# A change to a kernel

A Trainium2 kernel in raw Bass. Each change is traced through the code before it is run; then its result is given, and at the end why.

## The inputs

From the reference program:

~~~python
D_MODEL = 1024
BATCH = 1
SEQ = 256
DEPTH = 2
N_META = 16
N_A_LAYERS = DEPTH // 2
N_B_LAYERS = DEPTH - N_A_LAYERS
CONV_W = 3
N_HEADS = 8
QK_NOPE_DIM = 128
QK_ROPE_DIM = 64
V_DIM = 128
Q_RANK = 384
KV_RANK = 256
ROPE_THETA = 10000.0
Q_BLOCK = 128
N_GROUPS = 8
EXPERTS_PER_GROUP = 8
N_EXPERTS = N_GROUPS * EXPERTS_PER_GROUP
TOP_K_IN_GROUP = 2
D_EXPERT = 256
EXPERT_BLOCK = 128
NORM_EPS = 1e-6
MIX_WIDTH = 2 * D_MODEL
HEAD_DIM = 128
HGRN_WIDTH = MIX_WIDTH // 2
NSA_WIDTH = MIX_WIDTH - HGRN_WIDTH
HGRN_HEADS = HGRN_WIDTH // HEAD_DIM
NSA_HEADS = NSA_WIDTH // HEAD_DIM
NSA_KV_GROUPS = 2
NSA_HEADS_PER_GROUP = NSA_HEADS // NSA_KV_GROUPS
KV_WIDTH = NSA_KV_GROUPS * HEAD_DIM
N_BRANCHES = 3
HGRN_CHUNK = 64
CMP_BLOCK = 32
CMP_STRIDE = 16
SEL_BLOCK = 64
N_SELECT = 16
WINDOW = 512
ROPE_THETA_2 = 500000.0
ROT_DIM = HEAD_DIM // 4
FORCE_SCORE = 1e4
IN_COLS = sum(IN_SPLITS)
_drawn_inputs = setup_inputs
def setup_inputs(seed=0):
    out = dict(first_inputs(seed))
    for name, value in second_inputs(seed + 1).items():
        if name != "x":
            out[name + "_2"] = value
    return out
def setup_inputs(seed=0):
    import zlib
    import numpy as np
    out = dict(_drawn_inputs(seed))
    spreads = {}
    factors = {'kv_norm_g': 6.676,
     'ckv_norm_g': 6.503,
     'cq_norm_g': 8.0,
     'cmp_pos_k_2': 8.0,
     'cmp_b1_k_2': 64.0,
     'cmp_b1_v_2': 8.0}
    for name, (base, spread) in spreads.items():
        noise = np.random.default_rng([zlib.crc32(name.encode()), seed]).standard_normal(out[name].shape)
        drawn = base * np.exp(spread * noise) if base else spread * noise
        out[name] = __import__('jax').numpy.asarray(drawn.astype(out[name].dtype))
    for name, factor in factors.items():
        out[name] = (out[name] * factor).astype(out[name].dtype)
    return out
~~~

## The kernel

This version passes the check below. Parts that the changes do not touch are left out, as marked.

~~~python
from contextlib import ExitStack
import concourse.bass as bass
from concourse import mybir
F32 = mybir.dt.float32
F32R = mybir.dt.float32r
I32 = mybir.dt.int32
U32 = mybir.dt.uint32
ALU = mybir.AluOpType
ACT = mybir.ActivationFunctionType
AX = mybir.AxisListType.X
P = 128
D = 1024
DC = D // P
META = 16
SEQ = 256
T = META + SEQ
TT = 3
TP = TT * P
HEADS = 8
# ... lines 20 to 23 left out
G = 8
EG = 8
NE = G * EG
QUADS = NE // 4
# ... lines 28 to 30 left out
MLA_SCALE = 192.0 ** -0.5
NSA_SCALE = 128.0 ** -0.5
MASKED = -1e30
NCMP = 15
LEVELS = (64, 32, 16, 8, 4, 2)
CHUNK = 64
PAIRS = 2 * HEADS
# ... lines 38 to 42 left out
F_F, F_Q, F_NQ, F_KS, F_KW, F_KC, F_VC, F_HZ, F_NZ = 0, 8, 16, 24, 26, 28, 30, 32, 40
SPLITS = dict(hq=1024, hf=1024, hi=1024, hz=1024, nq=1024, kc=256, vc=256, ks=256, vs=256, kw=256, vw=256, ng=24, nz=1024)
def units_2():
    at, first = 0, {}
# ... lines 47 to 50 left out
    for name, kind, to in (("hf", "f", F_F), ("hq", "f", F_Q), ("hi", "v", 0), ("kc", "f", F_KC), ("vc", "f", F_VC),
                           ("ks", "f", F_KS), ("kw", "f", F_KW), ("nq", "f", F_NQ), ("vs", "v", 4), ("vw", "v", 5),
                           ("nz", "f", F_NZ), ("hz", "f", F_HZ)):
        for u in range(SPLITS[name] // 256):
            out.append((first[name] + 256 * u, kind, to + u * (2 if kind == "f" else 1)))
    return out, first["ng"]
COLUMNS_2, GATE_COLUMN = units_2()
UNITS_2 = [(kind, to) for _, kind, to in COLUMNS_2]
U_HF, U_HI, U_KC, U_VC, U_KS, U_KW, U_NQ, U_VS, U_VW, U_NZ, U_HZ = 0, 8, 12, 13, 14, 15, 16, 20, 21, 22, 26
FIRST = [("unit", u) for u in range(U_KC)]
JOBS = [[("unit", U_KC), ("unit", U_VC)],
        [("unit", U_KS)],
# ... lines 63 to 74 stand in the diff
    for what, n in MAKES:
        at += 2 if what == "unit" else 1
        out[what, n] = at
    return out, at
MADE, LAYER_TILES = tiles_2()
def fetched_2():
    at, out = 0, {}
    for what, n in MAKES:
        at += {"unit": 1, "c1": 2}.get(what, 0)
        out[what, n] = at
    return out, at
FETCHED, LAST_FETCHED = fetched_2()
def splits_2(layer):
    at = layer * L2_UNITS
    return [at + FETCHED[m] - 1 for m in MAKES if m[0] == "unit"] + [at + LAST_FETCHED + u for u in range(8)]
CONST = dict(ident=128, ones=128, upper=128, iota=(ROUNDS + 1) * SLOT, rounds=ROUNDS, revidx=8, valid=3,
             mask=P, cmask=2 * NCMP, cvalid=2 * NCMP, reset=SEQ, lev=7 * P,
             cosm=T, sinm=T, rotm=P, cosn=SEQ, sinn=SEQ, rotn=32, cosc=NCMP, sinc=NCMP)
# ... lines 93 to 97 left out
    at, out = 0, {}
# ... lines 99 to 107 left out
    def next(self, sem, k=1):
        self.seen[sem.name] = self.seen.get(sem.name, 0) + k
        self.eng.wait_ge(sem, self.seen[sem.name])
class Chain(Turns):
# ... lines 112 to 114 left out
    def link(self, ins, sem=None):
        sem = sem or self.sem
        ins.then_inc(sem, 1)
        self.next(sem)
def build(nc, h_in, consts_in, vecs_in, dense, experts, out):
    with ExitStack() as ctx:
# ... lines 121 to 140 left out
        arena, arena_parts = sb_both("arena", [P, ARENA], [P, (DC + 48 + 12) * SEQ])
        psum = ctx.enter_context(nc.psum_tensor("banks", [P, 8, 512], F32))
# ... lines 143 to 146 left out
        def V(name, of=vecs):
            a, n = VEC_AT[name]
            return of[:, a:a + n]
# ... lines 150 to 167 left out
        dve_chain, act_chain = sem("dve_chain"), sem("act_chain")
        cv_pe, cv_c, cv_y = sem("cv_pe"), sem("cv_c"), sem("cv_y")
        pr_done, pr_add = sem("pr_done"), sem("pr_add")
        MOE = ("landed0 landed1 landed2 landed3 landed4 landed5 used lg_done xr_done xr_ready dg_ready exp_done "
               "route_ready rank_done iter_ready st_ready stw_ready stw_done prep_done xs_ready sw_ready silu_done h_ready "
               "ht_done ht_ready dn_done ya_ready yd_ready cmb_done add_done").split()
        moe_sem = [{n: sem(f"m{layer}_{n}") for n in MOE} for layer in range(2)]
        ml = {n: sem(f"mla_{n}") for n in ("a_done a_copied kr_copied pj_done pj_copied krot_done kr_ready rot_done q_ready sc_done "
# ... lines 176 to 182 stand in the diff
        a = Place()
        cv_n, cv_yt = a(DC, T), a(DC, T)
        cv_csb, cv_z, cv_t = a(2, T), a(T + 2), a(T)
        a = Place()
        mo_n, mo_row = a(DC, TP), a(TT, D)
        mo_xs, mo_st, mo_stw, mo_sw = a(DC, P), a(TT, 4, SLOT), a(TT, 4, SLOT), a(TP)
        mo_silu, mo_h, mo_ht, mo_y = a(2 * P), a(2 * P), a(2, P), a(D)
        mo_rank, mo_w, mo_a, mo_tmp = a(TT, NE), a(TT, NE), a(TT, NE), a(TT, NE)
        r8 = [a(TT, 8) for _ in range(10)]
        r1 = [a(TT) for _ in range(10)]
# ... lines 193 to 197 left out
        ml_kn, ml_v, ml_qn = a(HEADS, T), a(TT, D), a(HEADS, T)
        ml_qr = a(HEADS // 2, T)
        ml_e, ml_pt = [a(3 * P + T), a(3 * P + T)], [a(2 * T), a(2 * T)]
        ml_st = [(a(TT), a(TT), a(TT)) for _ in range(2)]
        ml_o = a(HEADS, T)
        a = Place()
        b_at_0 = a.at
        b_n, b_p, b_v = a(DC, SEQ), a(48, SEQ), a(6, 2, SEQ)
        over = a.at
        b_g, b_k, b_b, b_ke, b_qe = (a(HEADS, SEQ) for _ in range(5))
        under = a.at
# ... lines 209 to 215 stand in the diff
        a = Place(b_at_0, arena_parts)
        n_parts, p_parts, v_parts = a(DC, SEQ), a(48, SEQ), a(12, SEQ)
        b_ns = [p_parts[:, F_F:F_F + DC, :], n_parts]
        b_ohs = [p_parts[:, F_Q:F_Q + HEADS, :], p_parts[:, F_HZ:F_HZ + HEADS, :]]
        b_ons = [v_parts[:, 0:HEADS, :], p_parts[:, F_NZ:F_NZ + HEADS, :]]
        a = Place(over)
        n_kp = [a(32, 2, NCMP), a(32, 2, NCMP)]
        assert a.at <= over + HEADS * SEQ
        a = Place(over)
        n_kc, n_vc, n_crt = a(2, NCMP), a(2, P), a(2, NCMP)
        a = Place(over + HEADS * SEQ)
        n_e = [a(2, 3 * P) for _ in range(2)]
        n_pt = [a(2, 4 * P) for _ in range(2)]
        n_st = [(a(4), a(4), a(4)) for _ in range(2)]
        n_cs, n_cmx, n_csum = a(2, HEADS * NCMP), a(2 * HEADS), a(2 * HEADS)
        assert a.at <= over + 3 * HEADS * SEQ
        def wide(v):
            return v.rearrange("p a b -> p (a b)")
        block = ctx.enter_context(nc.Block())
        @block.sync
        def _(sp):
            sp.dma_start(wide(hT[:, :, :]), h_in).then_inc(tokens_in, 16)
# ... lines 238 to 285 left out
            for layer in range(2):
                for what, n in MAKES:
# ... lines 288 to 292 left out
            for c in range(0, DC, 2):
                sp.wait_ge(b2["x_new"], 2 * DC + c + 2)
                sp.dma_start(out[:, c * SEQ:(c + 2) * SEQ], wide(x2[:, c:c + 2, :])).then_inc(stored, 16)
            sp.wait_ge(stored, 16 * DC // 2)
        @block.tensor
        def _(pe):
            t = Turns(pe)
            n_unit, n_res, n_tile, n_2, n_split = 0, 0, 0, 0, 0
# ... lines 301 to 428 left out
            def mla():
# ... lines 430 to 454 left out
                def tile(n=4):
                    nonlocal n_out
                    if n_out >= n:
                        pe.wait_ge(ml["pj_copied"], n_out - n + 1)
# ... lines 459 to 507 left out
                def scores(h):
                    if h >= 2:
                        pe.wait_ge(ml["e_done"], h - 1)
                        pe.wait_ge(ml["pj_copied"], 19 + h)
# ... lines 512 to 547 left out
            def layer2(layer):
                nonlocal n_tile
                first_tile = n_tile
                norm_sum(b_qe, DC, SEQ, 7)
                fresh = [True] * DC
                w = None
                def both(views, index):
                    return [x[index] for x in views]
# ... lines 556 to 559 left out
                def bank(only=None):
                    nonlocal n_tile
                    n_tile += 1
                    if only is None:
                        if n_tile > 4:
                            pe.wait_ge(b2["pj_copied"], n_tile - 4)
                        return (n_tile - 1 - first_tile) % 4
                    pe.wait_ge(b2["pj_copied"], n_tile - 1)
                    return only
                def tile(u, half, only=None):
# ... lines 570 to 573 left out
                    cut = slice(half * P, half * P + P)
                    for k in range(8):
                        normed_2(k)
                        every = (slice(None), k, slice(None))
                        if UNITS_2[u][0] == "v":
                            m = mm3(o, both(b_ns, (slice(None), k, cut)), both(w, every), k, 8)
                        else:
                            m = mm3(o, both(w, (slice(None), k, cut)), both(b_ns, every), k, 8)
                    m.then_inc(b2["pj_done"], 1)
                def make(what, n):
                    if what == "unit":
# ... lines 585 to 587 left out
                    if what == "rot":
                        pe.wait_ge(b2["pj_copied"], first_tile + MADE["unit", n])
                        src = b_p[0:32, UNITS_2[n][1]:UNITS_2[n][1] + 2, :]
                        m = mm(psum[0:32, bank(), :], C("rotn")[0:32, :], wide(src), 0, 1)
                    if what == "c1":
                        o = psum[:, bank(), 0:2 * NCMP]
                        t.next(b2["kp_ready"])
                        for part in range(2):
                            v = unit_2(16, P)
                            for k in range(16):
# ... lines 598 to 604 stand in the diff
                            for g in range(2):
                                m = mm(o[0:NCMP, g * P:g * P + P], n_c1[1][:, g, :], V(f"w2v{layer}"), 0, 1)
                    if what == "crot":
                        o = psum[0:32, bank(), 0:2 * NCMP]
                        pe.wait_ge(b2["pj_copied"], first_tile + MADE["c2", 0])
                        m = mm(o, C("rotn")[0:32, :], wide(n_kc[0:32]), 0, 1)
                    m.then_inc(b2["pj_done"], 1)
                for m in FIRST:
                    make(*m)
                wng = [x.rearrange("p (k n) -> p k n", k=8) for x in (wng_hi[:, :], V(f"wng{layer}", vecs_parts))]
                for i in range(2):
                    for k in range(8):
                        m = mm3(psum[:, 4, i * 24:i * 24 + 24], both(b_ns, (slice(None), k, slice(i * P, i * P + P))),
                                both(wng, (slice(None), k, slice(None))), k, 8)
                m.then_inc(b2["ng_done"], 1)
                t.next(b2["gate_ready"])
                for job in range(9):
                    for m in JOBS[job]:
                        make(*m)
                    for part in range(2):
                        heads = range(4 * part, 4 * part + 4)
                        if job:
                            pe.wait_ge(b2["lv_at"], 18 * layer + 2 * job - (part == 0 and job < 8))
                        if job < 8:
                            t.next(b2["lv_kq"])
                        keys, queries = (b_ke, b_qe) if job < 8 else (b_k, b_p[:, F_Q:F_Q + HEADS])
                        for h in heads:
                            if job == 7:
                                m = mm(flat[:, 2048 + h * P:2048 + h * P + P], b_ke[:, h, 0:P], b_qe[:, h, P:SEQ], 0, 1)
                                continue
# ... lines 635 to 638 left out
                make(*BEFORE_HEADS[0])
# ... lines 640 to 646 left out
                m.then_inc(b2["av_done"], 1)
                make(*BEFORE_HEADS[1])
                t.next(b2["osq"])
                for i in range(4):
                    m = mm(psum[:, 4 + i, :], C("ones"), b_d[:, i * 512:i * 512 + 512], 0, 1)
                m.then_inc(b2["osum"], 1)
                def scores(h):
                    if h >= 2:
                        pe.wait_ge(b2["e_done"], HEADS * layer + h - 1)
                    for br, keys in ((0, F_KS), (1, F_KW)):
                        k = b_p[:, keys + h // 4, :]
                        for i, at, n in ((0, 0, P), (1, P, SEQ)):
                            b = 2 * (h % 2) + br
                            mm(psum[:, b, at:at + n], b_p[:, F_NQ + h, i * P:i * P + P], k[:, 0:n], 0, 2)
                            m = pe.matmul(psum[:, b, at + n - P:at + n], C("ident"), C("mask"), start=False, stop=True)
                    m.then_inc(b2["sc_done"], 1)
                t.next(b2["rope_done"], 6)
                pe.wait_ge(b2["pj_copied"], n_tile)
                scores(0)
                scores(1)
                t.next(b2["crope_done"])
                t.next(b2["oroot"])
                for i in range(2):
                    for h in range(HEADS):
                        at = (i * HEADS + h) * NCMP
                        m = mm(psum[:, 6, at:at + NCMP], b_p[:, F_NQ + h, i * P:i * P + P], n_kc[:, h // 4, :], 0, 1)
                m.then_inc(b2["csc_done"], 1)
# ... lines 674 to 692 left out
                for h in range(HEADS):
# ... lines 694 to 712 left out
                    cut = slice(g * P, g * P + P)
# ... lines 714 to 720 left out
                for u in range(2, 4):
                    if u == 3:
                        t.next(b2["o_n"], HEADS)
                        pe.wait_ge(b2["pj_copied"], n_tile)
# ... lines 725 to 739 left out
        def _(act):
# ... lines 741 to 743 left out
            def norm_root(n, w, bank):
                t.next(nrm_sum)
                act.activation(root[:, 0:w], psum[:, bank, 0:w], ACT.Sqrt, scale=1.0 / n, bias=eps[:, :]).then_inc(nrm_root, 1)
            def copy(o, i):
                return act.activation(o, i, ACT.Copy)
            def conv():
# ... lines 750 to 754 left out
                for j in range(4):
                    for half in range(2):
                        act.wait_ge(cv_pe, 6 * j + 3 + half)
                        copy(cv_csb[:, half, :], psum[:, 3 * half + 1, 0:T]).then_inc(cv_c, 1)
            def moe(layer):
# ... lines 760 to 768 left out
                for n in range(2):
                    act.wait_ge(s["dg_ready"], n + 1)
                    act.activation(wide(r8[2 + 4 * n]), wide(r8[1 + 4 * n]), ACT.Exp).then_inc(s["exp_done"], 1)
                def tokens(n):
                    act.wait_ge(s["prep_done"], n)
                    copy(wide(mo_xs), flat[:, 0:D]).then_inc(s["xs_ready"], 1)
# ... lines 775 to 777 left out
                with act.Fori(0, n) as i:
                    act.wait_ge(s["used"], i * QU + 8)
                    act.activation(mo_silu[:, :], psum[:, 3, 0:256], ACT.Silu).then_inc(s["silu_done"], 1)
                    tokens(i + 2)
                    act.wait_ge(s["stw_done"], i + 2)
                    copy(mo_sw[:, :], psum[:, 2, 0:TP]).then_inc(s["sw_ready"], 1)
                    act.wait_ge(s["used"], i * QU + 10)
                    copy(mo_y[:, 0:512], psum[:, 4, :]).then_inc(s["ya_ready"], 1)
# ... lines 786 to 791 left out
            def mla():
                norm_root(D, T, 5)
                t.next(ml["a_done"])
                for i in range(2):
                    copy(ml_ckv[:, i, :], psum[:, i, 0:T])
                    square(ml_sq[:, i, :], psum[:, i, 0:T])
                t.next(ml["a_done"])
                copy(ml_kr[:, :], psum[:, 2, 0:T]).then_inc(ml["kr_copied"], 1)
                copy(ml_cq[:, 2, :], psum[:, 3, 0:T]).then_inc(ml["a_copied"], 1)
# ... lines 801 to 804 left out
                for i in range(2):
                    copy(ml_cq[:, i, :], psum[:, 4 + i, 0:T])
# ... lines 807 to 814 left out
                def copy_next(only=None):
# ... lines 816 to 818 left out
                    copy(o, psum[0:rows, n_out % 4 if only is None else only, 0:w]).then_inc(ml["pj_copied"], 1)
                    n_out += 1
                def exps(h):
                    _, least, total = ml_st[h % 2]
                    t.next(ml["mx_ready"])
                    for i in range(TT):
                        n, keys = min(P, T - i * P), min(T, i * P + P)
                        b, at, to_ = 2 * (h % 2) + i // 2, (0, P, 0)[i], (0, P, 3 * P)[i]
                        m = act.activation(ml_e[h % 2][0:n, to_:to_ + keys], psum[0:n, b, at:at + keys], ACT.Exp,
                                           scale=MLA_SCALE, bias=least[0:n, i:i + 1], accum_out=total[0:n, i:i + 1])
# ... lines 829 to 836 left out
                for h in range(HEADS):
                    t.next(ml["pt_done"])
                    pt, b = ml_pt[h % 2], 4 + h % 2
                    copy(pt[:, 0:2 * T - P], psum[:, b, 0:2 * T - P]).then_inc(ml["pt_copied"], 1)
                    n = T - 2 * P
                    copy(pt[0:n, 2 * T - P:2 * T - P + n], psum[0:n, b, 2 * T - P:2 * T - P + n]).then_inc(ml["pt_copied"], 1)
# ... lines 843 to 847 left out
                    copy(ml_o[:, h, :], psum[:, 6, 0:T]).then_inc(ml["o_ready"], 1)
            n_tile = 0
            to_split = [n for layer in range(2) for n in splits_2(layer)]
            def upper(last):
                while to_split and to_split[0] <= last:
# ... lines 853 to 855 left out
                    copy(ring_parts[:, PAIRS_OF_SLOTS + slot, :], ring[:, slot, :]).then_inc(b2["w_hi"], 1)
            def land(what, n, layer, halves=(0, 1), only=None):
                nonlocal n_tile
                if what in ("unit", "c1") and 0 in halves:
                    upper(L2_UNITS * layer + FETCHED[what, n] + 1)
                for half in halves if what == "unit" else (0,):
                    b = (n_tile - LAYER_TILES * layer) % 4 if only is None else only
                    t.next(b2["pj_done"])
                    n_tile += 1
# ... lines 865 to 877 stand in the diff
                        else:
                            m = copy(wide(n_vc[0:NCMP]), psum[0:NCMP, b, 0:2 * P])
                    if what == "crot":
                        m = copy(wide(n_crt[0:32]), psum[0:32, b, 0:2 * NCMP])
                    m.then_inc(b2["pj_copied"], 1)
            def layer2(layer):
                for c in range(DC):
                    t.next(b2["x_new"])
                    square(b_qe[:, c, :], x2[:, c, :])
                if layer == 0:
                    upper(1)
                norm_root(D, SEQ, 7)
                for c in range(DC):
                    t.next(b2["n_new"])
                    copy(b_ns[0][:, c, :], b_n[:, c, :]).then_inc(b2["n_hi"], 1)
                for m in FIRST[:4]:
                    land(*m, layer)
                t.next(b2["lin_ready"])
                f = wide(b_ke)
                act.wait_ge(b2["pj_copied"], LAYER_TILES * layer + 8)
                act.activation(wide(b_g), f, ACT.Sigmoid)
                act.activation(wide(b_k), f, ACT.Sigmoid, scale=-1.0).then_inc(b2["sig_done"], 1)
                for m in FIRST[4:8]:
                    land(*m, layer)
                t.next(b2["lin_ready"])
                act.activation(wide(b_g), wide(b_g), ACT.Ln).then_inc(b2["ln_done"], 1)
                for m in FIRST[8:]:
                    land(*m, layer)
                t.next(b2["ng_done"])
                act.activation(wide(n_gate), psum[:, 4, 0:48], ACT.Sigmoid).then_inc(b2["gate_ready"], 1)
                half_d = [b_d[:, part * D:part * D + D] for part in range(2)]
                for job in range(9):
# ... lines 910 to 926 stand in the diff
                def exps(h):
                    _, least, total = n_st[h % 2]
                    t.next(b2["mx_ready"])
                    for br in range(2):
                        for i, at, n in ((0, 0, P), (1, P, SEQ)):
                            c = 2 * br + i
                            m = act.activation(n_e[h % 2][:, br, at:at + n], psum[:, 2 * (h % 2) + br, at:at + n], ACT.Exp,
                                               scale=NSA_SCALE, bias=least[:, c:c + 1], accum_out=total[:, c:c + 1])
                    m.then_inc(b2["e_done"], 1)
                exps(0)
                t.next(b2["cs_ready"])
                act.activation(wide(n_cs), wide(n_cs), ACT.Exp).then_inc(b2["ce_done"], 1)
                exps(1)
                for h in range(HEADS):
                    pt = n_pt[h % 2]
                    if h < len(IN_HEADS):
                        land(*IN_HEADS[h], layer, halves=(0,), only=7)
                    t.next(b2["pt_done"])
                    copy(pt[:, 0, 0:3 * P], psum[:, 4, 0:3 * P]).then_inc(b2["pta_copied"], 1)
                    copy(pt[0:NCMP, 0, 3 * P:4 * P], psum[0:NCMP, 4, 3 * P:4 * P]).then_inc(b2["pta_copied"], 1)
                    if h + 2 < HEADS:
                        exps(h + 2)
                    if h < len(IN_HEADS):
# ... lines 950 to 959 stand in the diff
                upper(L2_UNITS * layer + LAST_FETCHED + 5)
                for c in range(DC):
                    upper(L2_UNITS * layer + LAST_FETCHED + 6 + c // 2)
                    act.wait_ge(b2["wo_done"], 16 * layer + DC + c + 1)
                    square(b_qe[:, c, :], psum[:, c, 0:SEQ])
                    copy(b_p[:, c, :], psum[:, c, 0:SEQ]).then_inc(b2["wo_copied"], 1)
                norm_root(D, SEQ, 0)
# ... lines 967 to 970 left out
            norm_root(D, SEQ, 0)
            t.next(b2["lb_d"])
            act.activation(wide(b_lbt), wide(b_lbt), ACT.Exp).then_inc(b2["lb_e"], 1)
# ... lines 974 to 976 left out
        def _(gp):
            t = Turns(gp)
            n_2 = 0
            def lower(lo, whole, hi):
                return gp.tensor_tensor(lo, whole, hi, ALU.subtract)
# ... lines 982 to 985 left out
                lower(ring_parts[:, slot, :], ring[:, slot, :], ring_parts[:, PAIRS_OF_SLOTS + slot, :])\
                    .then_inc(b2["w_ready"], 1)
            def layer2(layer):
                nonlocal n_2
                t.next(b2["x_new"], DC if layer else 1)
                gates, hi = V(f"wng{layer}"), wng_hi[:, :]
                gp.tensor_copy(hi, gates).then_inc(b2["g_hi"], 1)
# ... lines 993 to 1002 stand in the diff
                            for c in range(DC):
# ... lines 1004 to 1012 stand in the diff
                    t.next(b2["on_hi"])
                    lower(b_ons[1][:, h, :], b_p[:, F_NZ + h, :], b_ons[0][:, h, :]).then_inc(b2["on_lo"], 1)
                for _ in range(4):
                    split_unit()
            layer2(0)
            t.next(b2["x_new"], DC - 1)
            layer2(1)
        @block.vector
        def _(v):
            t = Chain(v, dve_chain)
            def norm(x, n, w, outs):
                t.next(nrm_root)
                t.link(v.reciprocal(root[:, 0:w], root[:, 0:w]))
# ... lines 1026 to 1030 left out
            def tt(o, a, b, op, sem=None):
                t.link(v.tensor_tensor(o, a, b, op), sem)
            def ts(o, a, s1, op1, s2=None, op2=None, sem=None):
                t.link(v.tensor_scalar(o, a, s1, s2, op1, op2) if op2 else v.tensor_scalar(o, a, s1, None, op1), sem)
            def stt(o, a, s, b, op1, op2, sem=None):
                t.link(v.scalar_tensor_tensor(o, a, s, b, op1, op2), sem)
            def red(o, a, op, sem=None):
                t.link(v.tensor_reduce(o, a, AX, op), sem)
            def rep(a, n):
                return a.unsqueeze(len(a.shape)).to_broadcast([*a.shape, n])
            def rep_mid(a, n):
                return a.unsqueeze(1).to_broadcast([a.shape[0], n, a.shape[1]])
            def residual():
                for c in range(DC):
                    t.next(pr_done)
                    tt(hT[:, c, :], hT[:, c, :], psum[:, 6 + c % 2, 0:T], ALU.add, pr_add)
            def conv():
                t.link(v.memset(eps[:, :], EPS), eps_set)
                t.link(v.memset(cv_z[:, 0:2], 0.0))
                t.next(tokens_in, 16)
                t.next(const_in, 32)
                norm(hT[:, :, :], DC, T, [(cv_n, V("mix0"), nrm_out)])
                cw = V("convw").rearrange("p (k c) -> p k c", k=3)
                for j in range(4):
                    for half in range(2):
# ... lines 1056 to 1059 left out
                        ts(cv_t, cv_z[:, 0:T], cw[:, 0, c:c + 1], ALU.mult)
                        for k in range(1, 3):
                            stt(cv_t, cv_z[:, k:T + k], cw[:, k, c:c + 1], cv_t, ALU.mult, ALU.add)
                        tt(cv_yt[:, c, :], cv_t, psum[:, 3 * half, 0:T], ALU.mult, cv_y)
                residual()
            def moe(layer):
                s = moe_sem[layer]
                t.link(v.memset(mo_n[:, :, T:TP], 0.0))
                norm(hT[:, :, :], DC, T, [(mo_n, V(f"ffn{layer}"), nrm_out)])
# ... lines 1069 to 1071 left out
                def first(oh, hit, i):
                    tt(r8[9], hit, revidx, ALU.mult)
                    red(r1[i], r8[9], ALU.max)
                    tt(oh, r8[9], rep(r1[i], 8), ALU.is_equal)
                gmax, gsum, pg = r1[0], r1[1], r1[2]
                red(gmax, lg[:, :, 0:8], ALU.max)
                tt(r8[1], lg[:, :, 0:8], rep(gmax, 8), ALU.subtract, s["dg_ready"])
                ts(r8[0], r8[1], 0.0, ALU.is_equal)
                grp = r8[3]
                first(grp, r8[0], 9)
                tt(grp, grp, rep(C("valid"), 8), ALU.mult)
# ... lines 1083 to 1085 left out
                part = flat_tmp.rearrange("p (t g e) -> p t g e", t=TT, g=G)
# ... lines 1087 to 1117 left out
                ts(mo_rank, mo_tmp, -1.0, ALU.add, sem=s["add_done"])
# ... lines 1119 to 1134 left out
                def add(i, c):
                    v.wait_ge(s["cmb_done"], i * DC + c + 1)
                    v.tensor_tensor(hT[:, c, :], hT[:, c, :], psum[:, 6 + c % 2, 0:T], ALU.add).then_inc(s["add_done"], 1)
# ... lines 1138 to 1140 left out
                with v.Fori(0, n) as i:
# ... lines 1142 to 1151 left out
                    v.tensor_copy(wide(mo_ht), psum[:, 3, 0:256]).then_inc(s["ht_ready"], 1)
# ... lines 1153 to 1161 left out
            def rope(x, rot, cos, sin, tmp, sem=None):
                tt(tmp, rot, sin, ALU.mult)
                tt(x, x, cos, ALU.mult)
                tt(x, x, tmp, ALU.add, sem)
            def mla():
# ... lines 1167 to 1169 left out
                t.link(v.memset(ml_krz, 0.0))
                norm(hT[:, :, :], DC, T, [(ml_kv, V("kvg"), nrm_out), (ml_q, V("mix1"), nrm_out)])
                norm(ml_ckv, 2, T, [(ml_ckvn, V("ckvg"), nrm_out)])
                t.next(ml["krot_done"])
                rope(ml_kr, psum[:, 6, 0:T], C("cosm"), C("sinm"), ml_rt[:, 0, :])
                t.link(v.tensor_copy(ml_krz[0:64, 0, :], ml_kr[0:64, :]))
                t.link(v.tensor_copy(ml_krz[64:P, 1, :], ml_kr[64:P, :]), ml["kr_ready"])
                norm(ml_cq, 3, T, [(ml_cqn, V("cqg"), nrm_out)])
                t.next(ml["rot_done"])
                rope(ml_qr, psum[:, 4:8, 0:T], rep_mid(C("cosm"), 4), rep_mid(C("sinm"), 4), ml_rt, ml["q_ready"])
                def maxima(h):
                    mx, least, _ = ml_st[h % 2]
# ... lines 1182 to 1186 left out
                    t.link(m)
                    ts(least, mx, -MLA_SCALE, ALU.mult, sem=ml["mx_ready"])
                maxima(0)
                maxima(1)
                for h in range(HEADS):
                    e, (_, _, total) = ml_e[h % 2], ml_st[h % 2]
                    t.next(ml["e_done"])
                    t.link(v.reciprocal(total, total))
# ... lines 1195 to 1197 left out
                    t.link(m, ml["p_ready"])
# ... lines 1199 to 1201 left out
            def bounds():
                lg = V("lbl").rearrange("p (l c) -> p l c", l=2)
                tt(b_bl, lg[:, 0], lg[:, 1], ALU.max)
                tt(b_lbt, lg, rep_mid(b_bl, 2), ALU.subtract, b2["lb_d"])
                t.next(b2["lb_e"])
                tt(b_bl, b_lbt[:, 0], b_lbt[:, 1], ALU.add)
                t.link(v.reciprocal(b_bl, b_bl))
                tt(b_lbt, b_lbt, rep_mid(b_bl, 2), ALU.mult)
                tt(b_lb[:, 0], b_lbt[:, 0], b_lbt[:, 0], ALU.subtract)
                tt(b_lb[:, 1], b_lbt[:, 0], b_lbt[:, 1], ALU.add)
                tt(b_lb[:, 1], b_lb[:, 1], b_lbt[:, 0], ALU.subtract)
                ts(b_lb, b_lb, 0.0, ALU.max)
                ts(b_lbi, b_lb, -1.0, ALU.mult, 1.0, ALU.add)
            def layer2(layer):
                made = LAYER_TILES * layer
                def landed_by(what, n):
                    v.wait_ge(b2["pj_copied"], made + MADE[what, n])
                norm(x2, DC, SEQ, [(b_n, V(f"pre{layer}"), b2["n_new"])])
                t.link(v.memset(wide(b_at), 0.0), b2["lin_ready"])
                t.next(b2["sig_done"])
                tt(b_g, b_g, rep(b_lbi[:, layer], SEQ), ALU.mult)
                tt(b_g, b_g, rep(b_lb[:, layer], SEQ), ALU.add)
                ts(b_g, b_g, LN_LEAST, ALU.max, sem=b2["lin_ready"])
                tt(b_k, b_k, rep(b_lbi[:, layer], SEQ), ALU.mult)
                t.next(b2["ln_done"])
                for h in range(HEADS):
                    m = v.tensor_tensor_scan(b_b[:, h, :], C("reset"), b_g[:, h, :], 0.0, ALU.mult, ALU.add)
                t.link(m)
                q = b_p[:, F_Q:F_Q + HEADS, :]
                landed_by("unit", 7)
                masks = C("lev").rearrange("p (j t) -> p j t", j=7).bitcast(U32)
                def decay(job, part):
# ... lines 1234 to 1256 stand in the diff
                        t.next(b2["lv_mm"])
                        if job == 7:
                            at = 2048 + part * 4 * P
                            t.link(v.tensor_copy(wide(b_ax[:, 4 * part:4 * part + 4, :]), flat[:, at:at + 4 * P]), b2["lv_at"])
                            continue
                        mask = masks[:, job, :] if job < 7 else C("ident").bitcast(U32)
                        at = 2048 + part * D
                        t.link(v.copy_predicated(b_at[:, 8 * part:8 * part + 8, :], rep_mid(mask, 8),
                                                 flat[:, at:at + D].rearrange("p (k t) -> p k t", k=8)), b2["lv_at"])
                def rope_unit(u):
                    landed_by("rot", u)
                    x = b_p[0:32, UNITS_2[u][1]:UNITS_2[u][1] + 2, :]
                    rope(x, n_rt[0:32], rep_mid(C("cosn")[0:32, :], 2), rep_mid(C("sinn")[0:32, :], 2), n_rt[0:32], b2["rope_done"])
                def positions(kv):
                    landed_by("unit", (U_KC, U_VC)[kv])
                    x = b_p[:, (F_KC, F_VC)[kv]:(F_KC, F_VC)[kv] + 2, :]
                    pos = V(f"pos{'kv'[kv]}{layer}").rearrange("p (l o) -> p l o", l=2)
                    for part in range(2):
                        src = x[:, :, 16 * part:16 * part + 16 * NCMP].rearrange("p g (n l) -> p l g n", l=16)
                        at = pos[:, part].unsqueeze(2).unsqueeze(3).to_broadcast([P, 16, 2, NCMP])
                        m = v.tensor_tensor(n_kp[kv][:, 16 * part:16 * part + 16], src, at, ALU.add)
                    t.link(m, b2["kp_ready"])
                for job in range(9):
                    if job < 8:
                        decay(job, 0)
                        decay(job, 1)
                    if job in (1, 2):
                        positions(job - 1)
# ... lines 1285 to 1290 stand in the diff
                                 n_crt[0:32], b2["crope_done"])
# ... lines 1292 to 1303 stand in the diff
                def maxima(h):
                    mx, least, _ = n_st[h % 2]
                    t.next(b2["sc_done"])
                    for br in range(2):
                        for i, at, n in ((0, 0, P), (1, P, SEQ)):
                            c = 2 * br + i
                            m = v.tensor_reduce(mx[:, c:c + 1], psum[:, 2 * (h % 2) + br, at:at + n], AX, ALU.max)
                    t.link(m)
                    ts(least, mx, -NSA_SCALE, ALU.mult, sem=b2["mx_ready"])
                maxima(0)
                t.next(b2["csc_done"])
                scores = psum[:, 6, 0:2 * HEADS * NCMP].rearrange("p (i h n) -> p i h n", i=2, h=HEADS)
                ec = n_cs.rearrange("p i (h n) -> p i h n", h=HEADS)
                each = wide(n_cs).rearrange("p (k n) -> p k n", n=NCMP)
                cmask, cvalid = (C(n).rearrange("p (i n) -> p i n", i=2) for n in ("cmask", "cvalid"))
                for i in range(2):
                    m = v.scalar_tensor_tensor(ec[:, i], scores[:, i], NSA_SCALE, rep_mid(cmask[:, i], HEADS), ALU.mult, ALU.add)
                t.link(m)
                red(n_cmx, each, ALU.max)
                tt(each, each, rep(n_cmx, NCMP), ALU.subtract, b2["cs_ready"])
                maxima(1)
                t.next(b2["oroot"])
                stt(wide(b_ke), wide(b_ke), V(f"on{layer}"), wide(b_qe), ALU.mult, ALU.mult)
                t.next(b2["ce_done"])
                for i in range(2):
                    m = v.tensor_tensor(ec[:, i], ec[:, i], rep_mid(cvalid[:, i], HEADS), ALU.mult)
                t.link(m)
                red(n_csum, each, ALU.add)
                ts(n_csum, n_csum, 1e-30, ALU.max)
                t.link(v.reciprocal(n_csum, n_csum))
# ... lines 1334 to 1343 stand in the diff
                    t.next(b2["e_done"])
                    t.link(v.reciprocal(total, total))
                    total = total.rearrange("p (b i) -> p b i", b=2)
# ... lines 1347 to 1357 stand in the diff
                    if h + 2 < HEADS:
                        maxima(h + 2)
                    output(h)
                t.next(b2["wo_copied"], DC)
                y = b_p[:, 0:DC, :]
                t.next(nrm_root)
                t.link(v.reciprocal(root[:, 0:SEQ], root[:, 0:SEQ]))
                gain = V(f"post{layer}")
# ... lines 1366 to 1368 left out
                for c in range(DC):
                    t.next(dve_chain)
                    v.tensor_tensor(x2[:, c, :], x2[:, c, :], y[:, c, :], ALU.add).then_inc(b2["x_new"], 1)
                t.next(b2["x_new"], DC)
            flat_tmp = wide(mo_tmp)
# ... lines 1374 to 1377 left out
            norm(hT[:, :, META:T], DC, SEQ, [(x2, V("fing"), b2["x_new"])])
# ... lines 1379 to 1381 left out
def constants():
# ... lines 1383 to 1395 left out
    ended = 16 * np.arange(NCMP) + 31 <= token[:, :2, None]
    out["cmask"] = np.where(ended, 0.0, MASKED).reshape(P, -1)
    out["cvalid"] = ended.reshape(P, -1)
    out["reset"] = np.broadcast_to(np.arange(SEQ) % CHUNK != 0, (P, SEQ))
    levels = [(p[:, None] // n == p // n) & (p[:, None] % n < n // 2) & (p % n >= n // 2) for n in LEVELS + (P,)]
# ... lines 1401 to 1408 left out
    def tables(theta, dim, at, heads=1):
# ... lines 1410 to 1417 left out
    out["cosc"], out["sinc"] = tables(500000.0, 32, 16 * np.arange(NCMP) + 31)
    out["rotm"], out["rotn"] = rotation(32, 2), rotation(16)
    return np.concatenate([np.asarray(out[k], f).reshape(P, n) for k, n in CONST.items()], axis=1)
def laid_out(x):
# ... lines 1422 to 1438 left out
        for kv in "kv":
# ... lines 1440 to 1457 left out
        for what, n in MAKES:
# ... lines 1459 to 1465 left out
    gate = x["w_gate"].reshape(2, QUADS, 4, 8, P, 256)
# ... lines 1467 to 1483 left out
~~~

## The check

Each version is built for the chip and then run in the instruction-level simulator with its race detector on. The run must end, and the outputs must be finite and agree with the reference within bounds. A version can fail by a data race, a semaphore race, a deadlock, NaN or inf, wrong values, a read of memory that it has not written, or a refusal by the build. The simulator fills memory that was never written with NaN and refuses most reads of bytes that still belong to an earlier tile.

## Change 1, to the kernel above

~~~diff
--- before.py
+++ after.py
@@ -63,12 +63,14 @@
         [("unit", U_KW), ("rot", U_KS)],
         [("c1", 0), ("unit", U_NQ), ("rot", U_KW)],
         [("c1", 1), ("unit", U_NQ + 1), ("rot", U_NQ)],
-        [("c2", 0), ("c2", 1), ("unit", U_NQ + 2), ("rot", U_NQ + 1)],
-        [("unit", U_NQ + 3), ("crot", 0), ("rot", U_NQ + 2)],
-        [("unit", U_VS), ("rot", U_NQ + 3)],
+        [("unit", U_NQ + 2), ("rot", U_NQ + 1)],
+        [("c2", 0), ("c2", 1), ("unit", U_NQ + 3), ("rot", U_NQ + 2)],
+        [("unit", U_VS), ("crot", 0), ("rot", U_NQ + 3)],
         [("unit", U_VW)]]
-BEFORE_HEADS = [("unit", U_NZ), ("unit", U_NZ + 1)]
-IN_HEADS = [("unit", u) for u in range(U_NZ + 2, U_HZ + 4)]
+BEFORE_HEADS = [("unit", U_NZ), ("unit", U_HZ)]
+IN_HEADS = [("unit", u) for u in (U_NZ + 1, U_HZ + 1, U_NZ + 2, U_HZ + 2, U_HZ + 3, U_NZ + 3)]
+GATED = {1: (0, 1), 3: (2, 3), 4: (4,), 5: (5,)}
+HGRN_AT = {0: 0, 2: 1, 4: 2, 5: 3}
 MAKES = FIRST + [m for job in JOBS for m in job] + BEFORE_HEADS + IN_HEADS
 def tiles_2():
     at, out = 0, {}
@@ -176,7 +178,7 @@
                                            "mx_ready e_done p_ready pt_done pt_copied pv_done o_ready").split()}
         b2 = {n: sem(f"b2_{n}") for n in (
             "lb_d lb_e pj_done pj_copied ng_done gate_ready sig_done lin_ready ln_done lv_d lv_e lv_kq lv_mm lv_at "
-            "av_done o_copied osq osum oroot o_h rope_done kp_ready crope_done csc_done cs_ready ce_done "
+            "av_done o_copied osq osum oroot o_h rope_done kp_ready crope_done csc_done cs_ready ce_done c1_exp c1_ready z_ready "
             "sc_done mx_ready e_done p_ready pt_done pta_copied ptb_copied pv_done o_n "
             "wo_done wo_copied x_new landed0 landed1 landed2 g_hi w_hi w_ready n_new n_hi n_lo oh_hi oh_lo on_hi on_lo").split()}
         stored = sem("stored")
@@ -209,7 +211,7 @@
         b_at = a(PAIRS, P)
         b_lb, b_lbi, b_lbt, b_bl, n_gate = a(2, 8), a(2, 8), a(2, 8), a(8), a(2, 24)
         n_rt = a(2, SEQ)
-        n_c1 = [a(2, NCMP), a(2, NCMP)]
+        n_c1, n_ce = [a(2, NCMP), a(2, NCMP)], a(2, NCMP)
         b_d = hT[:, :, :].rearrange("p c t -> p (c t)")[:, 0:HEADS * SEQ]
         ax = VEC_AT["wr0"][0]
         b_ax = vecs[:, ax:ax + HEADS * P].rearrange("p (h t) -> p h t", h=HEADS)
@@ -598,7 +600,7 @@
                                 m = mm(o, v[:, k, :], wide(n_kp[n][:, 16 * part + k]), 16 * part + k, 32)
                     if what == "c2":
                         o = psum[:, bank(), :]
-                        pe.wait_ge(b2["pj_copied"], first_tile + MADE["c1", n])
+                        t.next(b2["c1_ready"])
                         if n == 0:
                             m = mm(o[:, 0:2 * NCMP], V(f"w2k{layer}"), wide(n_c1[0]), 0, 1)
                         else:
@@ -865,13 +867,19 @@
                     if what == "unit":
                         kind, to = UNITS_2[n]
                         o = b_v[:, to, half, :] if kind == "v" else (b_ke if n < U_HF + 4 else b_p)[:, to + half, :]
-                        m = act.activation(o, psum[:, b, 0:SEQ], ACT.Silu if n >= U_NZ else ACT.Copy)
+                        m = copy(o, psum[:, b, 0:SEQ])
                     if what == "rot":
                         if n != U_KS:
                             t.next(b2["rope_done"])
                         m = copy(wide(n_rt[0:32]), psum[0:32, b, :])
                     if what == "c1":
-                        m = act.activation(wide(n_c1[n]), psum[:, b, 0:2 * NCMP], ACT.Silu, bias=V(f"b1{'kv'[n]}{layer}"))
+                        act.activation(wide(n_c1[n]), psum[:, b, 0:2 * NCMP], ACT.Identity, bias=V(f"b1{'kv'[n]}{layer}"))\
+                           .then_inc(b2["pj_copied"], 1)
+                        act.wait_ge(b2["pj_copied"], n_tile)
+                        if n:
+                            act.wait_ge(b2["c1_ready"], 2 * layer + 1)
+                        act.activation(wide(n_ce), wide(n_c1[n]), ACT.Exp, scale=-1.0).then_inc(b2["c1_exp"], 1)
+                        continue
                     if what == "c2":
                         if n == 0:
                             m = copy(wide(n_kc), psum[:, b, 0:2 * NCMP])
@@ -910,17 +918,20 @@
                     if job < 8:
                         for x in half_d:
                             t.next(b2["lv_d"])
-                            act.activation(x, x, ACT.Abs).then_inc(act_chain, 1)
-                        for x in half_d:
-                            t.next(act_chain)
-                            act.activation(x, x, ACT.Exp, scale=-1.0).then_inc(b2["lv_e"], 1)
+                            act.activation(x, x, ACT.Exp).then_inc(b2["lv_e"], 1)
                     for m in JOBS[job]:
                         land(*m, layer)
                 t.next(b2["rope_done"])
+                def gate(units):
+                    act.wait_ge(b2["pj_copied"], n_tile)
+                    for _, u in units:
+                        x = wide(b_p[:, UNITS_2[u][1]:UNITS_2[u][1] + 2, :])
+                        act.activation(x, x, ACT.Silu).then_inc(b2["z_ready"], 1)
                 land(*BEFORE_HEADS[0], layer)
                 t.next(b2["av_done"])
                 copy(wide(b_ke), flat[:, 2048:4096]).then_inc(b2["o_copied"], 1)
                 land(*BEFORE_HEADS[1], layer)
+                gate(BEFORE_HEADS)
                 t.next(b2["osum"])
                 t.link(act.activation(wide(b_qe), flat[:, 2048:4096], ACT.Ln, scale=1.0 / P, bias=eps[:, :]))
                 act.activation(wide(b_qe), wide(b_qe), ACT.Exp, scale=-0.5).then_inc(b2["oroot"], 1)
@@ -950,10 +961,12 @@
                         land(*IN_HEADS[h], layer, halves=(1,), only=7)
                     if h >= len(IN_HEADS):
                         upper(L2_UNITS * layer + LAST_FETCHED + h - len(IN_HEADS) + 2)
-                    if 3 <= h < 7:
+                    if h in GATED:
+                        gate([IN_HEADS[n] for n in GATED[h]])
+                    if h in HGRN_AT:
                         t.next(b2["o_h"])
-                        at = slice(2 * (h - 3), 2 * (h - 3) + 2)
-                        copy(b_ohs[0][:, at, :], b_p[:, F_HZ + at.start:F_HZ + at.stop, :]).then_inc(b2["oh_hi"], 1)
+                        at = HGRN_AT[h]
+                        copy(b_ohs[0][:, 2 * at:2 * at + 2, :], b_p[:, F_HZ + 2 * at:F_HZ + 2 * at + 2, :]).then_inc(b2["oh_hi"], 1)
                     t.next(b2["o_n"])
                     copy(b_ons[0][:, h, :], b_p[:, F_NZ + h, :]).then_inc(b2["on_hi"], 1)
                 upper(L2_UNITS * layer + LAST_FETCHED + 4)
@@ -993,10 +1006,10 @@
                 t.next(b2["g_hi"])
                 lower(V(f"wng{layer}", vecs_parts), gates, hi)
                 units = 0
-                for what, n in MAKES:
+                for what, n in FIRST + [m for job in JOBS for m in job] + BEFORE_HEADS + IN_HEADS[:2]:
                     if what == "c1":
                         n_2 += 2
-                    if what == "unit" and n < U_NZ + 4:
+                    if what == "unit":
                         split_unit()
                         units += 1
                         if units == 2:
@@ -1004,9 +1017,9 @@
                                 t.next(b2["n_hi"])
                                 lower(b_ns[1][:, c, :], b_n[:, c, :], b_ns[0][:, c, :]).then_inc(b2["n_lo"], 1)
                 for h in range(HEADS):
-                    if 3 <= h < 7:
+                    if h in HGRN_AT:
                         t.next(b2["oh_hi"])
-                        at = slice(2 * (h - 3), 2 * (h - 3) + 2)
+                        at = slice(2 * HGRN_AT[h], 2 * HGRN_AT[h] + 2)
                         lower(b_ohs[1][:, at, :], b_p[:, F_HZ + at.start:F_HZ + at.stop, :], b_ohs[0][:, at, :])\
                             .then_inc(b2["oh_lo"], 1)
                     split_unit()
@@ -1234,23 +1247,22 @@
                     b, d = wide(b_b[:, 4 * part:4 * part + 4, :]), b_d[:, part * D:part * D + D]
                     if job < len(LEVELS):
                         n = LEVELS[job]
-                        x = b.rearrange("p (k n) -> p k n", n=n)
-                        ref = x[:, :, n // 2 - 1:n // 2].to_broadcast([P, D // n, n])
-                        tt(d.rearrange("p (k n) -> p k n", n=n), x, ref, ALU.subtract, b2["lv_d"])
+                        x, o = (y.rearrange("p (k n) -> p k n", n=n) for y in (b, d))
+                        ref = x[:, :, n // 2 - 1:n // 2].to_broadcast([P, D // n, n // 2])
+                        v.tensor_tensor(o[:, :, 0:n // 2], ref, x[:, :, 0:n // 2], ALU.subtract)
+                        tt(o[:, :, n // 2:n], x[:, :, n // 2:n], ref, ALU.subtract, b2["lv_d"])
                         return
                     end = CHUNK - 1
                     if job == 6:
-                        x = b.rearrange("p (k c n) -> p k c n", c=2, n=CHUNK)
-                        o = d.rearrange("p (k c n) -> p k c n", c=2, n=CHUNK)
-                        tt(o[:, :, 0], x[:, :, 0], x[:, :, 0, end:].to_broadcast([P, PAIRS // 2, CHUNK]), ALU.subtract)
+                        x, o = (y.rearrange("p (k c n) -> p k c n", c=2, n=CHUNK) for y in (b, d))
+                        v.tensor_tensor(o[:, :, 0], x[:, :, 0, end:].to_broadcast([P, PAIRS // 2, CHUNK]), x[:, :, 0], ALU.subtract)
                         t.link(v.tensor_copy(o[:, :, 1], x[:, :, 1]), b2["lv_d"])
                         return
-                    x = b.rearrange("p (h c n) -> p h c n", c=4, n=CHUNK)
-                    o = d.rearrange("p (h c n) -> p h c n", c=4, n=CHUNK)
+                    x, o = (y.rearrange("p (h c n) -> p h c n", c=4, n=CHUNK) for y in (b, d))
                     tt(b_bl[:, 0:4], x[:, :, 0, end], x[:, :, 1, end], ALU.add)
-                    tt(o[:, :, 0], x[:, :, 0], rep(b_bl[:, 0:4], CHUNK), ALU.subtract)
-                    tt(o[:, :, 1], x[:, :, 1], x[:, :, 1, end:].to_broadcast([P, 4, CHUNK]), ALU.subtract)
-                    t.link(v.tensor_copy(o[:, :, 2], x[:, :, 2]))
+                    v.tensor_tensor(o[:, :, 0], rep(b_bl[:, 0:4], CHUNK), x[:, :, 0], ALU.subtract)
+                    v.tensor_tensor(o[:, :, 1], x[:, :, 1, end:].to_broadcast([P, 4, CHUNK]), x[:, :, 1], ALU.subtract)
+                    v.tensor_copy(o[:, :, 2], x[:, :, 2])
                     tt(o[:, :, 3], x[:, :, 3], x[:, :, 2, end:].to_broadcast([P, 4, CHUNK]), ALU.add, b2["lv_d"])
                 def gather(job):
                     for part in range(2):
@@ -1285,6 +1297,11 @@
                     for what, n in JOBS[job - 1] if job else []:
                         if what == "rot":
                             rope_unit(n)
+                        if what == "c1":
+                            t.next(b2["c1_exp"])
+                            ts(n_ce, n_ce, 1.0, ALU.add)
+                            t.link(v.reciprocal(n_ce, n_ce))
+                            tt(n_c1[n], n_c1[n], n_ce, ALU.mult, b2["c1_ready"])
                         if what == "crot":
                             landed_by("crot", 0)
                             rope(n_kc[0:32], n_crt[0:32], rep_mid(C("cosc")[0:32, :], 2), rep_mid(C("sinc")[0:32, :], 2),
@@ -1292,12 +1309,14 @@
                     if job:
                         gather(job - 1)
                     if job < 8:
-                        cut = (slice(0, SEQ), slice(0, SEQ)) if job < 7 else (slice(0, P), slice(P, SEQ))
+                        n = (LEVELS + (P, SEQ))[job]
                         for part in range(2):
                             t.next(b2["lv_e"])
-                            e, hs = b_d.rearrange("p (h n) -> p h n", h=HEADS), slice(4 * part, 4 * part + 4)
-                            tt(b_ke[:, hs, cut[0]], b_k[:, hs, cut[0]], e[:, hs, cut[0]], ALU.mult)
-                            tt(b_qe[:, hs, cut[1]], q[:, hs, cut[1]], e[:, hs, cut[1]], ALU.mult, b2["lv_kq"])
+                            hs = slice(4 * part, 4 * part + 4)
+                            e = b_d[:, part * D:part * D + D].rearrange("p (k n) -> p k n", n=n)
+                            ke, qe, k_, q_ = (wide(x[:, hs, :]).rearrange("p (k n) -> p k n", n=n) for x in (b_ke, b_qe, b_k, q))
+                            v.tensor_tensor(ke[:, :, 0:n // 2], k_[:, :, 0:n // 2], e[:, :, 0:n // 2], ALU.mult)
+                            tt(qe[:, :, n // 2:n], q_[:, :, n // 2:n], e[:, :, n // 2:n], ALU.mult, b2["lv_kq"])
                 gather(8)
                 t.next(b2["o_copied"])
                 tt(b_d, wide(b_ke), wide(b_ke), ALU.mult, b2["osq"])
@@ -1334,10 +1353,12 @@
                 gates = n_gate.rearrange("p i (h b) -> p i h b", b=3)
                 tt(n_csum.rearrange("p (i h) -> p i h", i=2), n_csum.rearrange("p (i h) -> p i h", i=2), gates[:, :, :, 0], ALU.mult)
                 tt(each, each, rep(n_csum, NCMP), ALU.mult)
+                def gated(u):
+                    v.wait_ge(b2["z_ready"], 8 * layer + (BEFORE_HEADS + IN_HEADS).index(("unit", u)) + 1)
                 def output(h):
                     t.next(b2["pv_done"])
                     tile = b_p[:, F_NZ + h, :]
-                    landed_by("unit", U_NZ + h // 2)
+                    gated(U_NZ + h // 2)
                     tt(tile, tile, psum[:, 6, 0:SEQ], ALU.mult, b2["o_n"])
                 for h in range(HEADS):
                     e, (_, _, total), pt = n_e[h % 2], n_st[h % 2], n_pt[h % 2]
@@ -1347,11 +1368,11 @@
                     tt(total, total, n_gate[:, :, 3 * h + 1:3 * h + 3].rearrange("p i b -> p b i"), ALU.mult)
                     v.tensor_tensor(e[:, :, 0:P], e[:, :, 0:P], rep(total[:, :, 0], P), ALU.mult)
                     tt(e[:, :, P:3 * P], e[:, :, P:3 * P], rep(total[:, :, 1], SEQ), ALU.mult, b2["p_ready"])
-                    u = h - 3 + U_HZ
-                    if U_HZ <= u < U_HZ + 4:
-                        landed_by("unit", u)
-                        hz = b_p[:, UNITS_2[u][1]:UNITS_2[u][1] + 2, :]
-                        tt(hz, hz, b_ke[:, 2 * (u - U_HZ):2 * (u - U_HZ) + 2, :], ALU.mult, b2["o_h"])
+                    if h in HGRN_AT:
+                        u = HGRN_AT[h]
+                        gated(U_HZ + u)
+                        hz = b_p[:, F_HZ + 2 * u:F_HZ + 2 * u + 2, :]
+                        tt(hz, hz, b_ke[:, 2 * u:2 * u + 2, :], ALU.mult, b2["o_h"])
                     t.next(b2["pt_done"])
                     v.tensor_copy(pt[:, 1, 0:3 * P], psum[:, 5, 0:3 * P]).then_inc(b2["ptb_copied"], 1)
                     v.tensor_copy(pt[0:NCMP, 1, 3 * P:4 * P], psum[0:NCMP, 5, 3 * P:4 * P]).then_inc(b2["ptb_copied"], 1)
~~~

### Trace

**Step 1, the hunks in order.**
- JOBS: `c2` moves from job 5 to job 6 and `crot` from job 6 to job 7. BEFORE_HEADS and IN_HEADS mix the NZ and HZ units. GATED and HGRN_AT are new.
- Semaphores: `c1_exp`, `c1_ready` and `z_ready` are added.
- Arena: `n_ce`, 2*15 floats (120 bytes), follows `n_c1`.
- PE `c2`: waits `c1_ready` instead of `pj_copied`.
- ACT `land`: z units become plain copies; c1 becomes Identity plus bias, then Exp(-x) into `n_ce`.
- ACT jobs: Abs and the `act_chain` pair go; one Exp per half remains. `gate` applies Silu in place.
- ACT heads: gates at h=1,3,4,5; `oh_hi` at h=0,2,4,5.
- Pool: the split list is spelled out; `oh_lo` follows HGRN_AT.
- DVE `decay`: signed differences, one half each way.
- DVE c1: 1+e, reciprocal, multiply.
- DVE products: keys in first halves, queries in second halves.
- DVE outputs: wait `z_ready` through `gated`.

**Step 2, the signs in `decay`.** Can Exp meet a positive argument? `b_b` is a running sum of logs of at most about 0, reset every 64. Level n=64: the first half is ref - x[i] with i <= 31, so the sum at 31 is the lower one and the result is <= 0. The second half is x - ref <= 0. At n=2 the first half is ref - x = 0, shape [P,512,1]. Job 6: `end - x0` <= 0 and x1 <= 0. Job 7: end0+end1-x0, end1-x1, x2 and x3+end2 are all <= 0. Each equals the old -|d|, so the values are unchanged.

**Step 3, halves left stale.** Does anything consume the unwritten halves of `b_ke` and `b_qe`? The PE products include them, but `copy_predicated` takes only places in `levels`: the same block, `p[:, None] % n < n // 2` and `p % n >= n // 2`. Those pair a first-half key with a second-half query. Job 6 uses n=128 with eight blocks per part (D/128), and its last mask matches. Job 7 reads `b_ke[:, h, 0:P]` and `b_qe[:, h, P:SEQ]`, exactly the halves of n=256. Job 8 uses `b_k` and q. In job 0 the stale bytes are hf copies in `b_ke` and squares of x2 in `b_qe`, all eight chunks written. They are finite, so neither unwritten memory nor NaN enters.

**Step 4, unlinked DVE instructions.** The first `v.tensor_tensor` in each pair carries no increment. Can ACT, after `lv_d`, see it unfinished? The PSUM page of the Trainium skill gives the Vector queue as strict FIFO, and the VectorE page says a next op not separated by a semaphore may read stale data from its predecessor. Here the second instruction of each pair reads nothing the first writes: the halves are disjoint. The increment on the later instruction also covers `e[:, :, 0:P]` before `p_ready` in the unchanged lines. In job 7 `b_bl` is written by a linked `tt` before its reader; decay(7,1) rewrites it only after the last linked `tt` of part 0.

`ke` is rewritten while PE might still read the previous job: `gather(job - 1)` comes first and takes `lv_mm` for both parts. That orders it.

**Step 5, ACT bookkeeping.** Two `act_chain` increments and two `t.next(act_chain)` leave together, so later counts agree. Each Exp waits one `lv_d`; each part increments `lv_d` once.

**Step 6, c1.** `n_tile` is raised before the branch, and Identity increments `pj_copied` to that number, so `act.wait_ge(b2["pj_copied"], n_tile)` is met by its own producer. `continue` skips the common increment, leaving one per tile. c1 0 is in JOBS[3], and DVE treats it in job 4, waiting `c1_exp` 1. c1 1 in ACT job 4 waits `c1_ready` 1 before overwriting `n_ce`. DVE produces that in job 4 after `decay(4, ·)`, needing only ACT job 3. ACT's own job-4 `lv_d` waits are satisfied by the same decays. DVE job 5 gives `c1_ready` 2, before its `lv_kq`. PE takes 1 and 2 in job 6, past job 5's `lv_kq`. Layer 1 needs 3 and 4; ACT's wait is `2*1+1` = 3. No cycle.

Could exp(-x) overflow? That needs x below about -88. `cmp_b1_k_2` is enlarged 64 times, but its base is not printed. Even inf would give reciprocal 0 and product -0; whether it counts against the check stays open, and it seems unlikely.

**Step 7, c2, crot, rope.** `n_kc` shares bytes with `n_kp[0]`. It is written after c2's `pj_done`, behind all c1 matmuls. `crot` in PE job 7 waits for `MADE["c2", 0]`, made in job 6. DVE handles it in job 8 and raises `crope_done`, which PE waits for before using `n_kc`. The ropes still number six: KS, KW and NQ..NQ+3. ACT's rot NQ+3 in job 7 waits for the rope of NQ+2, which DVE does in job 7 from ACT's job 6. That closes too.

**Step 8, gates.** The order is [NZ, HZ, NZ+1, HZ+1, NZ+2, HZ+2, HZ+3, NZ+3]. `z_ready` reaches 2 before the heads, 4 after h=1, 6 after h=3, 7 after h=4, 8 after h=5.
- Hgrn: h=0 needs 2, h=2 needs 4, h=4 needs 6, h=5 needs 7. The 2 comes before the heads, the others from earlier ACT heads.
- Outputs: h=0,1 need 1; h=2,3 need 3; h=4,5 need 5; h=6,7 need 8. All earlier.

Does ACT at h=3 need DVE h=4 before its gate? It needs `pt_done` of h=3 and `mx_ready` of head 5, made in DVE h=3. No. `gate` waits `pj_copied` for both halves before reading `b_p`, and `output` multiplies in place only after `z_ready`.

**Step 9, early oh copies.** `b_ohs[0]` lies at F_Q. At h=0 its columns 0 and 1 are written. PE's job 8 reads of q precede `av_done`, which ACT took. DVE reads of q precede `o_h`. `oh_lo` still comes in the order 0,1,2,3. The PE lines that wait for it are left out.

**Step 10, Pool.** Formerly units below 26 were split first; now 30 minus the last four, also 26. Then 8 + 4 give 38 = 30 + 8. IN_HEADS[k] needs Pool iteration k-2: for k=2 that is after `oh_hi` at ACT h=0, which needs only DVE h=0. k=4 needs iteration 2, with ACT h=2. k=5 needs iteration 3. No cycle. `n_2 += 2` still meets both c1.

**Step 11, space and operands.** `n_ce` adds 120 bytes; ARENA and the Place check are left out, so that total cannot be formed. All new ACT and DVE operands lie in SBUF or one PSUM input, with fp32 data.

**Step 12, weighing.** No printed line yields a fault. The riskiest new accesses are the half-written `b_ke`/`b_qe`, closed by the `levels` masks, and the in-place Silu, closed by `gated` counts 1 to 8. What remains open is the unseen ARENA bound, the unseen PE output lines and, from step 6, whether an inf from exp(-x) counts against the check. The forecast is a pass.

Verdict before the run: it passes the check (chance of passing: 83 in 100).

### Result

The version passed the check.

## Why change 1 passed

A near version failed with a data race:

~~~text
RaceCondition: Single-core race (core 0)
WRITE(arena) without proper synchronization with prior op READ(arena) which is DVE instruction #1090, but this WRITE is only synchronized with DVE instructions through #1087.
Prior Instruction I-10205 : DVE TensorTensor wait:S[dve_chain]>=234 out=[dt.float32@arena_set+30312:[[30440, 128], [1, 30]]] in=[dt.float32@arena_set+30312:[[30440, 128], [1, 30]], dt.float32@arena_set+30372:[[30440, 128], [1, 30]]] op=AluOpType.mult  update:S[b2_c1_ready]++1
[cut]
~~~

From that version to this one:

~~~diff
--- before.py
+++ after.py
@@ -878,5 +878,5 @@
                         act.wait_ge(b2["pj_copied"], n_tile)
                         if n:
-                            t.next(b2["c1_ready"])
+                            act.wait_ge(b2["c1_ready"], 2 * layer + 1)
                         act.activation(wide(n_ce), wide(n_c1[n]), ACT.Exp, scale=-1.0).then_inc(b2["c1_exp"], 1)
                         continue
~~~

The tightest spot is `n_ce`, one 30-element buffer per partition that both `c1` tiles share. ACT writes it with `Exp`; DVE then forms 1+e, its reciprocal and the product into `n_c1[n]`, and that last read raises `c1_ready`. ACT may write `n_ce` for `c1` 1 only after DVE's product for `c1` 0. By the code, `c1_ready` rises twice a layer: 1 and 2, then 3 and 4. The wait `act.wait_ge(b2["c1_ready"], 2 * layer + 1)` asks for 1 and then 3, exactly the `c1` 0 product of each layer.

The near version used `t.next(b2["c1_ready"])`, which adds one per call: 1, then 2. ACT makes this call once a layer, so in layer 1 it asked for 2, already reached in layer 0, and nothing held the `Exp` back. The message names DVE #1090, the multiply of offsets 30312 and 30372 that updates `b2_c1_ready`. The offsets differ by 60 elements, which is `n_c1[0]` against `n_ce`, so this is the `c1` 0 product. The writer is cut from the message; it is likely ACT's layer-1 `Exp` for `c1` 1. The deciding rule comes from the code's `next` and is confirmed by the message: a wait must ask for a value that is reached only after the guarded read. Whether silicon would show stale data is not run.

On a chip. No chip run of this version is shown, and a pass in the simulator leaves that open.

The trace in hindsight. The forecast was right. Step 6 decided it: it counted `c1_ready` as 1 and 2, then 3 and 4, and noted that ACT's wait is `2*1+1` = 3, the value the near version lacked. Step 12 ranked the half-written `b_ke`/`b_qe` and the in-place `Silu` as riskiest instead. Step 9 left open the PE lines that wait for `oh_lo`, step 11 the `ARENA` size, and step 6 whether `exp(-x)` overflows. The pass settles for this check that the arena fits, that those waits hold, and that no inf there fails the run.

To carry over. When one engine takes only some of a semaphore's increments, compare a relative wait such as `t.next` with the total over every layer, because a count that fits layer 0 can be already met in layer 1. Do this for each scratch buffer reused within a layer.
